# A change to a kernel

A Trainium2 kernel in Tile. Each change is traced through the code before it is run; then its result is given, and at the end why.

## The inputs

From the reference program:

~~~python
D_MODEL = 1024
BATCH = 1
SEQ = 256
DEPTH = 1
CHUNK = 64
N_META = 16
Q_BLOCK = 128
HEAD_DIM = 64
N_HEADS_FOX = 8
N_HEADS_SB = 8
WIDTH_FOX = N_HEADS_FOX * HEAD_DIM
WIDTH_SB = N_HEADS_SB * HEAD_DIM
D_FF = 2816
CONV_WIDTH = 3
EPS = 1e-6
SPLIT_SIZES = (WIDTH_FOX, WIDTH_FOX, WIDTH_FOX, N_HEADS_FOX,
               WIDTH_SB, WIDTH_SB, WIDTH_SB, D_MODEL, D_MODEL)
PROJ_WIDTH = sum(SPLIT_SIZES)
SPLIT_POINTS = tuple(sum(SPLIT_SIZES[:i + 1]) for i in range(len(SPLIT_SIZES) - 1))
PLE_DIM = 256
N_DIFF_HEADS = 8
DIFF_HEAD_DIM = 64
DIFF_V_DIM = 2 * DIFF_HEAD_DIM
N_RET_HEADS = 4
RET_KEY_DIM = 128
RET_VAL_DIM = 2 * RET_KEY_DIM
D_FF_2 = 4 * D_MODEL
RET_CHUNK = 128
DIFF_QK_W = N_DIFF_HEADS * 2 * DIFF_HEAD_DIM
DIFF_V_W = N_DIFF_HEADS * DIFF_V_DIM
RET_QK_W = N_RET_HEADS * RET_KEY_DIM
RET_V_W = N_RET_HEADS * RET_VAL_DIM
D_IN = sum(IN_SPLITS)
_drawn_inputs = setup_inputs
def setup_inputs(seed=0):
    out = dict(first_inputs(seed))
    for name, value in second_inputs(seed + 1).items():
        if name != "x":
            out[name + "_2"] = value
    return out
def setup_inputs(seed=0):
    import zlib
    import numpy as np
    out = dict(_drawn_inputs(seed))
    spreads = {}
    factors = {'conv_b': 3.039,
     'g_mix_2': 5.298,
     'lam_q1_2': 200.0,
     'lam_k1_2': 5.993,
     'lam_q2_2': 40.84,
     'lam_k2_2': 23.877,
     'g_diff_sub_2': 190.3,
     'g_ret_sub_2': 37.996,
     'g_mlp_2': 13.837,
     'g_ple_2': 200.0,
     'w_ple_gate_2': 31.568,
     'p_2': 8.0,
     'w_ple_2': 8.0}
    for name, (base, spread) in spreads.items():
        noise = np.random.default_rng([zlib.crc32(name.encode()), seed]).standard_normal(out[name].shape)
        drawn = base * np.exp(spread * noise) if base else spread * noise
        out[name] = __import__('jax').numpy.asarray(drawn.astype(out[name].dtype))
    for name, factor in factors.items():
        out[name] = (out[name] * factor).astype(out[name].dtype)
    return out
~~~

## The kernel

This version passes the check below. Parts that the changes do not touch are left out, as marked.

~~~python
from contextlib import ExitStack
import numpy as np
import concourse.bass as bass
import concourse.bass_isa as bass_isa
import concourse.tile as tile
from concourse import mybir
from concourse._compat import with_exitstack
F32 = mybir.dt.float32
F32R = mybir.dt.float32r
BF16 = mybir.dt.bfloat16
AF = mybir.ActivationFunctionType
ALU = mybir.AluOpType
AX = mybir.AxisListType
PSUM = bass.MemoryType.PSUM
P = 128
D = 1024
KD = D // P
L1 = 272
T0 = 14
NQ = L1 - T0
N2 = 256
FF1 = 2816
KF1 = FF1 // P
DOWN = ((0, 6), (6, 8), (14, 8))
FF2 = 4096
KF2 = FF2 // P
EPS = 1e-6
NEG = -1.0e30
BIG = 2.0 ** 120
LAM_INIT = 0.2
SLAB = 8 * 264
SIGMOID = "sigmoid_and_others"
EXP_LN = "natural_log_exp_and_others"
AHEAD = 2
RAW = 5
WARM = 10
TOK1 = ((0, 128), (128, 128), (256, 16))
TOKQ = ((0, 86), (86, 86), (172, 86))
TOK2 = ((0, 128), (128, 128))
def f32(ap):
    return ap.bitcast(F32)
class Weights:
    def __init__(self, nc, raw, hi, lo, plan):
        self.nc, self.rawp, self.hip, self.lop = nc, raw, hi, lo
        self.plan = plan
        self.raw, self.parts = {}, {}
        self.loaded = 0
        self.units = 0
        self.todo = []
        self.at = 0
    def load(self, upto):
        while self.loaded < min(upto, 2 * len(self.plan)):
            i, half = divmod(self.loaded, 2)
            src, nk, ncol = self.plan[i]
            k0, k1 = (nk // 2, nk) if half else (0, nk // 2)
            t = self.rawp.tile([P, SLAB // 2], F32, tag="raw", name="raw")
            v = t[:, :(k1 - k0) * ncol].rearrange("p (k c) -> p k c", k=k1 - k0)
            self.nc.sync.dma_start(v, src[k0 * P:k1 * P, :].rearrange("(k p) c -> p k c", p=P))
            self.raw[self.loaded] = t
            self.loaded += 1
    def split_unit(self):
# ... lines 62 to 64 left out
        _, nk, ncol = self.plan[i]
        if half == 0:
            self.parts[i] = (self.hip.tile([P, SLAB], F32R, tag="whi", name="whi"),
                             self.lop.tile([P, SLAB], F32R, tag="wlo", name="wlo"))
# ... lines 69 to 71 left out
        a, b = k0 * ncol, k1 * ncol
        w = self.raw.pop(self.units)[:, :b - a]
        self.nc.scalar.activation(hi[:, a:b], w, AF.Copy)
        self.todo.append((lo[:, a:b], w, hi[:, a:b]))
        self.units += 1
    def finish(self):
        for lo, w, hi in self.todo:
            self.nc.vector.tensor_tensor(lo, w, f32(hi), ALU.subtract)
        self.todo = []
        self.load(self.units + RAW)
    def start(self, n=None):
        lead = self.units - 2 * self.at
        for _ in range(min(2 * AHEAD - lead, n or (2 if lead < 2 else 1))):
            self.split_unit()
    def pump(self, n=None):
        self.start(n)
        self.finish()
    def next(self):
        i = self.at
        while self.units < 2 * (i + 1):
            self.split_unit()
            self.finish()
        self.at = i + 1
        _, nk, ncol = self.plan[i]
        hi, lo = self.parts.pop(i)
        return (hi[:, :nk * ncol].rearrange("p (k c) -> p k c", k=nk),
                lo[:, :nk * ncol].rearrange("p (k c) -> p k c", k=nk))
class Side:
    def __init__(self):
        self.evacs, self.first = [], []
        self.active, self.queue = [], []
        self.clock = 0
        self.due = 0
    def add(self, gen, gap=2.0):
        self.queue.append((gen, gap))
    @staticmethod
    def step(gens):
        keep = []
        for g in gens:
            try:
                next(g)
                keep.append(g)
            except StopIteration:
                pass
        return keep
    def evac(self):
        self.first = self.step(self.first)
        keep = []
        for stage, g in sorted(self.evacs, key=lambda e: e[0]):
            if self.step([g]):
                keep.append((stage + 1, g))
        self.evacs = keep
    def tick(self):
        self.clock += 1
        self.active = self.step(self.active)
        if self.queue and self.clock >= self.due:
            g, gap = self.queue.pop(0)
            self.due = max(self.due + gap, self.clock + gap - 0.75)
            self.active += self.step([g])
    def flush(self):
        while self.evacs:
            self.evac()
    def drain(self):
        while self.queue or self.active:
            self.tick()
# ... lines 137 to 141 left out
):
    nc = tc.nc
    ctx.enter_context(tc.manual_schedule())
    cp = ctx.enter_context(tc.tile_pool(name="const", bufs=1))
    up = ctx.enter_context(tc.tile_pool(name="act", bufs=1))
    rawp = ctx.enter_context(tc.tile_pool(name="rawp", bufs=RAW))
    hip = ctx.enter_context(tc.tile_pool(name="hip", bufs=3))
    lop = ctx.enter_context(tc.tile_pool(name="lop", bufs=3))
    tp = ctx.enter_context(tc.tile_pool(name="tmp", bufs=2))
    sp = ctx.enter_context(tc.tile_pool(name="small", bufs=2))
    mmp = ctx.enter_context(tc.tile_pool(name="mm", bufs=4, space=PSUM))
    atp = ctx.enter_context(tc.tile_pool(name="at", bufs=4, space=PSUM))
    V, A, T, G = nc.vector, nc.scalar, nc.tensor, nc.gpsimd
    w_in, w_in_2 = w_in[0], w_in_2[0]
    plan = []
    def cols(w, c0, n, k0=0, nk=KD):
        plan.append((w[k0 * P:(k0 + nk) * P, c0:c0 + n], nk, n))
    def all_cols(w, c0, width, step=256, nk=KD):
        for c in range(c0, c0 + width, step):
            cols(w, c, step, 0, nk)
# ... lines 162 to 176 left out
        for k, nk in DOWN:
# ... lines 178 to 190 left out
    all_cols(w_ple_gate[0], 0, D)
    ws = Weights(nc, rawp, hip, lop, plan)
    side = Side()
    def unit(tag, dtype=F32, shape=(P, KD, N2)):
        return up.tile(list(shape), dtype, tag=tag, name=tag)
    tab = cp.tile([P, 256], F32, name="tab")
    ident, ntri = tab[:, 0:128], tab[:, 128:256]
    misc = unit("ple", shape=(P, 2048))
    grow = misc[:, 0:512].rearrange("p (a c) -> p a c", a=4)
    gc = cp.tile([P, 256], F32, name="gc")
# ... lines 201 to 209 left out
    A.dma_start(htok2[0:16, :], x0[240:256, :])
    ws.load(1)
    nc.sync.dma_start(htok[16:128, 0, half:], x0[0:112, half:])
    A.dma_start(htok[:, 1, half:], x0[112:240, half:])
    ws.load(RAW)
    A.preload_act_table_set(EXP_LN)
    for r0, ap in ((0, g_mix[0]), (8, g_diff[0]), (9, g_ret[0].rearrange("h (a p) -> (h a p)", p=P)),
# ... lines 217 to 225 left out
    dist = cp.tile([P, 384], F32, name="dist")
    G.dma_start(dist, table[:, 1092:1476])
    bf = cp.tile([8, 1], F32, name="bf")
    G.dma_start(bf, b_forget.rearrange("a h -> h a"))
    lamv = cp.tile([1, 4, 64], F32, name="lamv")
    for i, ap in enumerate((lam_q1, lam_q2, lam_k1, lam_k2)):
        G.dma_start(lamv[:, i, :], ap)
    ones = cp.tile([P, P], F32, name="ones")
    nones = cp.tile([P, P], F32, name="nones")
    trir = cp.tile([P, P], F32R, name="trir")
    ss0 = cp.tile([P, 3], F32, name="ss0")
    epsc = cp.tile([P, 1], F32, name="epsc")
    ccol = cp.tile([P, 3, 8], F32, name="ccol")
    identb = cp.tile([P, P], BF16, name="identb")
    maskb = cp.tile([P, 2, 418], BF16, name="maskb")
# ... lines 241 to 247 left out
    def bank(pool, tag):
        return pool.tile([P, 512], F32, tag=tag, name=tag)
    def at():
        return bank(atp, "at")
    def mm():
        return bank(mmp, "mm")
    def mul(o, a, b):
        V.tensor_tensor(o, a, b, ALU.mult)
    def add(o, a, b):
        V.tensor_tensor(o, a, b, ALU.add)
    def stt(o, a, s, b, op0=ALU.mult, op1=ALU.mult):
        V.scalar_tensor_tensor(out=o, in0=a, scalar=s, in1=b, op0=op0, op1=op1)
    def split(hi, lo, src):
        A.activation(hi, src, AF.Copy)
        V.tensor_tensor(lo, src, f32(hi), ALU.subtract)
    def split_gain(hi, lo, src, g):
        A.activation(hi, src, AF.Identity, scale=g)
        stt(lo, src, g, f32(hi), ALU.mult, ALU.subtract)
    def mm3(ps, sh, sl, mh, ml, first, last, part=None):
        if part != 1:
            T.matmul(ps, sh, mh, start=first, stop=False)
            T.matmul(ps, sl, mh, start=False, stop=False)
        if part != 0:
            T.matmul(ps, sh, ml, start=False, stop=last)
    def feat_tile(ps, W, c, m, X, k, kx, s0, n, first, last, part=None):
        mm3(ps[:m, :n], W[0][:, k, c:c + m], W[1][:, k, c:c + m],
            X[0](kx)[:, s0:s0 + n], X[1](kx)[:, s0:s0 + n], first, last, part)
    def token_tile(ps, X, W, kx, k, t, first, last, part=None):
        ts = slice(t * P, (t + 1) * P)
        hi, lo = X[0](kx)[:, ts], X[1](kx)[:, ts]
        if part != 1:
            T.matmul(ps[:, 0:256], hi, W[0][:, k, :], start=first, stop=False)
            T.matmul(ps[:, 0:256], hi, W[1][:, k, :], start=False, stop=False)
        if part != 0:
            T.matmul(ps[:, 0:256], lo, W[0][:, k, :], start=False, stop=last)
    def chunks(hi, lo):
        return (lambda k: hi[:, k, :]), (lambda k: lo[:, k, :])
    def rstd_narrow(ss, rows, c, invn, cap=False):
        y0 = sp.tile([P, 16], F32, tag="ny", name="ny")[:rows, :c]
        t = sp.tile([P, 16], F32, tag="nt", name="nt")[:rows, :c]
        y = sp.tile([P, 16], F32, tag="nr", name="nr")[:rows, :c]
        hv = sp.tile([P, 16], F32, tag="nh", name="nh")[:rows, :c]
        if cap:
            v = sp.tile([P, 16], F32, tag="nv", name="nv")[:rows, :c]
            keep = sp.tile([P, 16], F32, tag="nk", name="nk")[:rows, :c]
# ... lines 293 to 295 left out
            low = sp.tile([P, 16], F32, tag="nl", name="nl")[:rows, :c]
# ... lines 297 to 299 left out
            A.activation(y0, v, AF.Ln)
            V.tensor_scalar(out=hv, in0=v, scalar1=-0.5, scalar2=None, op0=ALU.mult)
        else:
            A.activation(y0, ss, AF.Ln, bias=epsc[:rows, 0:1], scale=invn)
            V.tensor_scalar(out=hv, in0=ss, scalar1=-0.5 * invn, scalar2=-0.5 * EPS, op0=ALU.mult,
                            op1=ALU.add)
        A.activation(y0, y0, AF.Exp, scale=-0.5)
        if c <= 3:
            for i in range(c):
                stt(t[:, i:i + 1], y0[:, i:i + 1], y0[:, i:i + 1], hv[:, i:i + 1])
        else:
            mul(t, y0, y0)
            mul(t, t, hv)
        stt(y, t, 1.5, y0, ALU.add, ALU.mult)
        if cap:
            mul(y, y, keep)
        return y
    class Sums:
        def __init__(self, toks, count=KD, new=None, acc=False, early=False, mixed=False):
            self.toks, self.left, self.ps, self.new = toks, count, None, new or at
            self.acc, self.early, self.mixed, self.held = acc, early, mixed, None
        def tile(self, n):
            if self.acc and self.held is None:
                self.held = tp_tile("acc", n)
                return self.held
            return tp_tile("sq", n)
        def columns(self, sq):
            first = self.ps is None
            if first:
                self.ps = self.new()
            for i, (t0, n) in enumerate(self.toks):
                T.matmul(self.ps[:n, i:i + 1], sq[:, t0:t0 + n], ones[:, 0:1],
                         start=first and i == 0, stop=self.left == 0, skip_group_check=True)
        def add(self, sq):
            self.left -= 1
            if self.acc and self.left:
                if sq is not self.held:
                    eng = G if self.mixed and self.left % 2 else V
                    eng.tensor_tensor(self.held, self.held, sq, ALU.add)
                if self.left == 1 and self.early:
                    self.columns(self.held)
                return
            if self.acc and not self.early:
                self.columns(self.held)
            self.columns(sq)
        def rstd(self, invn=1.0 / D):
            rows = max(n for _, n in self.toks)
            n = len(self.toks)
            return rstd_narrow(self.ps[:rows, :n], rows, n, invn)
    def bcast(ps, y, toks):
        for i, (t0, n) in enumerate(toks):
            T.matmul(ps[:, t0:t0 + n], y[0:n, i:i + 1].to_broadcast([n, P]), ident[0:n, 0:n],
                     start=True, stop=True)
    def tp_tile(tag, n):
        if tag == "acc":
            return tp.tile([P, NQ], F32, tag="acc", name="acc", bufs=2)[:, :n]
        if n <= L1:
            return tp.tile([P, L1], F32, tag="s", name=tag, bufs=8)[:, :n]
        return tp.tile([P, 418], F32, tag="b", name=tag, bufs=7)[:, :n]
    def period(gen=None, split=True):
        if split:
            ws.start()
        side.evac()
        if gen is not None:
            side.evacs.append((0, gen))
        side.tick()
        if split:
            ws.finish()
    def feat_tiles(slabs, X, s0, n):
        for _ in range(slabs):
            W = ws.next()
            for c in range(0, W[0].shape[2] - W[0].shape[2] % P, P):
                yield lambda ps, k, nk, part=None, W=W, c=c: feat_tile(
                    ps, W, c, P, X, k, k, s0, n, k == 0, k == nk - 1, part)
    def token_tiles(slabs, X):
        for _ in range(slabs):
            W = ws.next()
            for t in range(2):
                yield lambda ps, k, nk, part=None, W=W, t=t: token_tile(
                    ps, X, W, k, k, t, k == 0, k == nk - 1)
    def linear(tiles, nk, evac, wave=0, make=None, sums=None, after=None, settle=9, hold=0, pump=(2, 4)):
        j = 0
        if wave:
            for _ in range(settle):
                if side.evacs:
                    side.evac()
            got = [next(tiles) for _ in range(wave)]
            pss = [mm() for _ in got]
            sqs = []
            for k in range(nk):
                if make is not None:
                    sqs.append(make(k))
                for part in ((0, 1) if make is not None else (None,)):
                    for ps, f in zip(pss, got):
                        f(ps, k, nk, part)
                if sums is not None and k:
                    sums.add(sqs[k - 1])
                if make is None and k in pump:
                    ws.pump(1)
                if k == nk - 2:
                    side.flush()
            if sums is not None:
                sums.add(sqs[nk - 1])
            if after is not None:
                side.first = side.step([after])
            for ps in pss:
                side.evacs.append((0, evac(ps, j)))
                side.tick()
                j += 1
            if after is None:
                side.evac()
                ws.pump()
        for f in tiles:
            ps = mm()
            for k in range(nk):
                f(ps, k, nk)
                if k == 4 and side.first:
                    side.first = side.step(side.first)
            period(evac(ps, j), j + 1 != hold)
            j += 1
    def deep(groups, kall, X, n, evac, hold=False):
        side.flush()
        for g in range(groups):
            pss = [mm(), mm()]
            for k0 in range(0, kall, 8):
                W = ws.next()
                nk = min(8, kall - k0)
                for t in range(2):
                    for k in range(nk):
                        feat_tile(pss[t], W, t * P, P, X, k, k0 + k, 0, n,
                                  k0 + k == 0, k0 + k == kall - 1)
                    last = k0 + nk == kall
                    period(evac(pss[t], 2 * g + t) if last else None,
                           not hold or not last or 2 * g + t + 1 < 2 * groups)
    R = cp.tile([P, KD, NQ], F32, name="R")
    xh = unit("xh", F32R, (P, KD, L1))
    xl = unit("xl", F32R, (P, KD, L1))
    X1 = chunks(xh, xl)
    zb = cp.tile([P, 512], BF16, name="zb")
    V.memset(zb, 0.0)
    ps = mm()
    for _ in range(WARM):
        T.matmul(ps, zb[:, 0:P], zb, start=True, stop=True)
# ... lines 443 to 450 left out
    def head_transpose(k):
        ps = at()
        ks = slice(k * P, (k + 1) * P)
        T.transpose(ps[:, 0:128], htok[:, 0, ks], ident)
        T.transpose(ps[:, 128:256], htok[:, 1, ks], ident)
        T.transpose(ps[:, 256:272], htok2[0:16, ks], ident[0:16, 0:16])
        return ps
    heads = {}
    junk = unit("u3", shape=(P, 2, D))
    def sumsq(o, src, acc):
        V.tensor_tensor_reduce(out=o, in0=src, in1=src, op0=ALU.mult, op1=ALU.add, scale=1.0,
                               scalar=0.0, accum_out=acc)
    sumsq(junk[0:16, 1], htok2[0:16, :], ss0[0:16, 2:3])
    def head_high(k):
        A.activation(xh[:, k, :], heads[k][:, 0:L1], AF.Identity, scale=gc[:, k:k + 1])
    def head_make(k):
# ... lines 467 to 474 left out
        stt(xl[:, k, :], heads[k][:, 0:L1], gc[:, k:k + 1], f32(xh[:, k, :]), ALU.mult, ALU.subtract)
        A.activation(R[:, k, :], heads.pop(k)[:, T0:L1], AF.Copy)
        if k in (0, 4, 6):
            ws.split_unit()
        if k == 7:
            sumsq(junk[:, 1], htok[:, 1, :], ss0[:, 1:2])
            A.activation(junk[:, 0], htok[:, 0, :], AF.Square, accum_out=ss0[:, 0:1])
        if k in (1, 5, 7):
            ws.finish()
    rb = up.tile([P, L1], F32, tag="rbA", name="rb")
    rb8 = up.tile([P, NQ], F32, tag="rbB", name="rb8")
    def first_stats():
        y = rstd_narrow(ss0, P, 3, 1.0 / D)
        yield
        ps = at()
        bcast(ps, y, TOK1)
        A.activation(rb, ps[:, :L1], AF.Copy)
        A.activation(rb8, ps[:, T0:L1], AF.Copy, scale=0.125)
    def set_up():
        A.activation(maskb.rearrange("p a c -> p (a c)"), mask32, AF.Copy)
        A.activation(identb, ident, AF.Copy)
        A.activation(trir, ntri, AF.Copy)
        ps = at()
        T.transpose(ps[:, 32:73], grow[0:41, 1, :], ident[0:41, 0:41])
        T.transpose(ps[:, 73:161], grow[0:88, 2, :], ident[0:88, 0:88])
        T.transpose(ps[:, 161:249], grow[0:88, 3, :], ident[0:88, 0:88])
        A.activation(gc[:, 32:249], ps[:, 32:249], AF.Copy)
        V.tensor_scalar(out=gc[:, 40:41], in0=gc[:, 40:41], scalar1=1.0 - LAM_INIT, scalar2=None,
                        op0=ALU.mult)
        yield
    nlam = cp.tile([P, 1], F32, name="nlam")
    def lam_task():
        t = sp.tile([1, 2, 64], F32, tag="lt", name="lt")
        s = sp.tile([1, 4], F32, tag="ls", name="ls")
        mul(t, lamv[:, 0:2, :], lamv[:, 2:4, :])
        V.tensor_reduce(out=s[:, 0:2], in_=t, axis=AX.X, op=ALU.add)
        A.activation(s[:, 0:2], s[:, 0:2], AF.Exp)
        V.tensor_tensor(s[:, 2:3], s[:, 1:2], s[:, 0:1], ALU.subtract)
        V.tensor_scalar(out=s[:, 3:4], in0=s[:, 2:3], scalar1=-LAM_INIT, scalar2=None, op0=ALU.add)
        yield
        ps = at()
        T.matmul(ps[:, 0:1], ones[0:1, :], s[0:1, 3:4], start=True, stop=True)
        V.tensor_copy(nlam, ps[:, 0:1])
    G_MIX, G_DIFF, G_RET, G_MLP, G_PLE, G_FIN = 32, 40, 41, 49, 57, 65
    CW, CB = (73, 117, 161), 205
    def g1(i):
        return gc[:, i:i + 1]
# ... lines 522 to 527 left out
    def ev_v(ps, c, fox):
        vf = tp_tile("vf", L1)
        mul(vf, ps[:, :L1], rb)
        yield
# ... lines 532 to 537 left out
        if fox:
# ... lines 539 to 541 left out
            A.activation(vext2[:, 2 * c + 1, 64:128], pt[0:16, 320:384], AF.Copy)
        else:
            A.activation(vb[:, :, c * P:(c + 1) * P], v, AF.Copy)
            A.activation(vb2[:, c * P:(c + 1) * P], pt[0:16, 256:384], AF.Copy)
    def ev_f(ps):
        nx = tp_tile("fn", L1)[0:8]
        t = tp_tile("ft", L1)[0:8]
        mul(nx, ps[0:8, :L1], rb[0:8, :])
        V.tensor_scalar(out=nx, in0=nx, scalar1=-1.0, scalar2=bf, op0=ALU.mult, op1=ALU.subtract)
        A.activation(t, nx, AF.Abs)
        A.activation(t, t, AF.Exp, scale=-1.0)
        A.activation(t, t, AF.Ln, bias=1.0)
        yield
        stt(nx, nx, 0.0, t, ALU.max, ALU.add)
        V.tensor_tensor_scan(out=t, data0=nx, data1=nx, initial=0.0, op0=ALU.add, op1=ALU.bypass)
# ... lines 557 to 563 left out
    def ev_k(k):
        def go(ps, c):
            mul(k[:, c, :], ps[:, :L1], rb)
            yield
        return go
    def ev_q(q, task, gap):
        def go(ps, c):
            mul(q[:, c, :], ps[:, :NQ], rb8)
            side.add(task(c), gap)
            yield
        return go
    ROWS = (slice(0, 64), slice(64, 128))
    def scores(S, m, k, q, c):
        for i in range(2):
            T.matmul(S[i][:, 0:418], identb, maskb[:, m, :], start=True, stop=False,
                     skip_group_check=True)
        for o, kk, qq in ((slice(0, 258), slice(0, 128), slice(0, 258)),
                          (slice(258, 402), slice(128, 256), slice(114, 258)),
                          (slice(402, 418), slice(256, 272), slice(242, 258))):
            for i, r in enumerate(ROWS):
                T.matmul(S[i][0:kk.stop - kk.start, o], k[r, c, kk], q[r, c, qq], start=False,
                         stop=kk.stop == 272, skip_group_check=True)
    def fox(c):
        heads = (2 * c, 2 * c + 1)
        S = [at(), at()]
        scores(S, 0, ka, qa, c)
        yield
        mx = []
        for i, h in enumerate(heads):
            m = tp_tile("m", NQ)
            V.tensor_scalar(out=m, in0=S[i][:, 0:258], scalar1=ccol[:, 0, h:h + 1], scalar2=None,
                            op0=ALU.add)
            stt(m[:, 114:258], S[i][:, 258:402], ccol[:, 1, h:h + 1], m[:, 114:258], ALU.add, ALU.max)
            stt(m[:, 242:258], S[i][:, 402:418], ccol[:, 2, h:h + 1], m[:, 242:258], ALU.add, ALU.max)
            mx.append(tp_tile("mx", NQ))
            G.partition_all_reduce(mx[i], m, P, bass_isa.ReduceOp.max)
        yield
        yield
        es = []
        for i, h in enumerate(heads):
            e = tp_tile("e", 418)
            for k, (o, n) in enumerate(((0, 258), (258, 144), (402, 16))):
                stt(e[:, o:o + n], S[i][:, o:o + n], ccol[:, k, h:h + 1], mx[i][:, 258 - n:258],
                    ALU.add, ALU.subtract)
            A.activation(e, e, AF.Exp)
            es.append(e)
        yield
        ps = [at(), at()]
        for i, h in enumerate(heads):
            e = es[i]
            T.matmul(ps[i][:, 0:258], vext[:, 0, h, :], e[:, 0:258], start=True, stop=False,
# ... lines 615 to 619 left out
        yield
        po, pd = tp_tile("po", NQ), tp_tile("pd", NQ)
        for i, r in enumerate(ROWS):
            A.activation(po[r], ps[i][r, :NQ], AF.Copy)
            A.activation(pd[r], ps[i][ROWS[1 - i], :NQ], AF.Copy)
# ... lines 625 to 628 left out
    def sbk(c):
        S = [at(), at()]
# ... lines 631 to 633 left out
        for s in S:
            a = tp_tile("e", 418)
            A.activation(a, s[:, 0:418], AF.Abs)
            A.activation(a, a, AF.Exp, scale=-1.0)
            A.activation(a, a, AF.Ln, bias=1.0)
            stt(a, s[:, 0:418], 0.0, a, ALU.max, ALU.add)
            ah, al = [tp.tile([P, 418], F32R, tag="b", name="sp", bufs=7) for _ in range(2)]
            split(ah, al, a)
            parts.append((a, ah, al))
        yield
        for s, (a, ah, al) in zip(S, parts):
# ... lines 645 to 649 left out
        yield
        es = [tp_tile("p", 418) for _ in S]
        for e, s in zip(es, S):
            A.activation(e, s[:, 0:418], AF.Exp)
        ps = at()
        for o, v, x, first in ((slice(0, 258), lambda hs: vb[:, 0, hs], lambda e: e[:, 0:258], True),
                               (slice(114, 258), lambda hs: vb[:, 1, hs], lambda e: e[:, 258:402], False),
                               (slice(242, 258), lambda hs: vb2[:, hs], lambda e: e[0:16, 402:418], False)):
            for i, r in enumerate(ROWS):
                h = 2 * c + i
                T.matmul(ps[r, o], v(slice(h * 64, h * 64 + 64)), x(es[i]), start=first,
# ... lines 661 to 663 left out
    def va_phase():
        W = None
        for i in range(2):
            units = ws.units
            W = W2 = None
            if i == 0:
                pss = [mm(), mm()]
                ws.split_unit()
                ws.finish()
                for k in range(KD):
                    head_make(k)
                    if k == 0:
                        W = ws.next()
                    for part in range(2):
                        for c in range(2):
                            feat_tile(pss[c], W, c * P, P, X1, k, k, 0, L1, k == 0, k == KD - 1,
                                      part)
                side.first = side.step([first_stats()])
                side.add(set_up())
                side.add(lam_task())
                for c in range(2):
                    side.evacs.append((0, ev_v(pss[c], c, True)))
            else:
                W = ws.next()
                for c in range(2):
                    ps = mm()
                    for k in range(KD):
                        feat_tile(ps, W, c * P, P, X1, k, k, 0, L1, k == 0, k == KD - 1)
                    period(ev_v(ps, 2 + c, True))
        ps = mm()
        for k in range(KD):
            feat_tile(ps, W, 256, 8, X1, k, k, 0, L1, k == 0, k == KD - 1)
        period(ev_f(ps))
    def at_offset(evac, j0):
        return lambda ps, j: evac(ps, j + j0)
    va_phase()
    Oh = unit("u2", F32R, (P, KD, NQ))
    Ol = unit("u3", F32R, (P, KD, NQ))
    for i in (0, 2):
        linear(feat_tiles(1, X1, 0, L1), KD, at_offset(ev_k(ka), i))
        linear(feat_tiles(1, X1, T0, NQ), KD, at_offset(ev_q(qa, fox, 4.0), i))
    linear(feat_tiles(2, X1, 0, L1), KD, ev_k(kb))
    linear(feat_tiles(2, X1, T0, NQ), KD, ev_q(qb, sbk, 3.0))
    linear(feat_tiles(2, X1, 0, L1), KD, lambda ps, c: ev_v(ps, c, False))
    ga = unit("u0", shape=(P, KD, NQ))
    gb = unit("u1", shape=(P, KD, NQ))
    def ev_gate(ps, j):
        mul((ga if j < 8 else gb)[:, j % 8, :], ps[:, :NQ], rbq)
        yield
    linear(feat_tiles(8, X1, T0, NQ), KD, ev_gate)
    side.flush()
    side.drain()
    def sigmoids():
        A.preload_act_table_set(SIGMOID)
        for g in (ga, gb):
            for k in range(0, KD, 2):
                A.activation(g[:, k:k + 2, :], g[:, k:k + 2, :], AF.Sigmoid)
                yield
        A.preload_act_table_set(EXP_LN)
    side.active += side.step([sigmoids()])
    def ev_fox(ps, j):
        mul(ga[:, j, :], ps[:, :NQ], ga[:, j, :])
        yield
    xh = unit("xh", F32R, (P, KD, L1))
    xl = unit("xl", F32R, (P, KD, L1))
    X1 = chunks(xh, xl)
    def ev_mix(ps, j):
        t = tp_tile("t", NQ)
        mul(t, ps[:, :NQ], gb[:, j, :])
        add(t, t, ga[:, j, :])
        A.activation(xh[:, j, 0:NQ], t, AF.Copy)
        yield
        V.tensor_tensor(xl[:, j, 0:NQ], t, f32(xh[:, j, 0:NQ]), ALU.subtract)
    OB = (lambda k: Oh[:, 4 + k, :]), (lambda k: Ol[:, 4 + k, :])
    linear(feat_tiles(2, chunks(Oh, Ol), 0, NQ), 4, ev_fox)
    linear(feat_tiles(2, OB, 0, NQ), 4, ev_mix)
    ptok = unit("u4", shape=(P, 2, 256))
    G.dma_start(ptok, p_2[0, 0].rearrange("(t p) c -> p t c", p=P))
    pwr = unit("u0", shape=(P, 2, D))
    G.dma_start(pwr, w_ple[0].rearrange("(k p) c -> p k c", p=P))
    pwh, pwl = unit("u1", F32R, (P, 2, D)), unit("u2", F32R, (P, 2, D))
    pw = unit("u6", F32R, (P, 4, N2))
    ph, pl = pw[:, 0:2, :], pw[:, 2:4, :]
    raw = unit("u7", shape=(P, KD, NQ))
    def ev_raw(n, sums):
        def go(ps, j):
            sq = sums.tile(n)
            A.activation(sq, ps[:, :n], AF.Square)
            A.activation(raw[:, j, 0:n], ps[:, :n], AF.Copy)
            yield
            sums.add(sq)
        return go
    def p_prep():
        for k in range(2):
            ps = at()
            for t in range(2):
                T.transpose(ps[:, t * P:(t + 1) * P], ptok[:, t, k * P:(k + 1) * P], ident)
            yield
            split(ph[:, k, :], pl[:, k, :], ps[:, 0:N2])
        yield
        for k in range(2):
            split(pwh[:, k, :], pwl[:, k, :], pwr[:, k, :])
            yield
    side.add(p_prep())
    sm = Sums(TOKQ, acc=True, early=True)
    linear(feat_tiles(4, X1, 0, NQ), KD, ev_raw(NQ, sm), wave=3, hold=KD)
    side.drain()
    ple = unit("ple", shape=(P, 2, D))
    def residual(sums, after, toks, off, n, gout, gnext, fill):
        side.evac()
        fill(0)
        side.flush()
        y = sums.rstd()
        ws.start(1)
        fill(1)
        pb = at()
        bcast(pb, y, toks)
        fill(2)
        hi = unit("xh", F32R, (P, KD, L1))
        lo = unit("xl", F32R, (P, KD, L1))
        sqs = {}
        def res(k):
            return R[:, k, off:off + n]
        def normed(k, eng):
            t = tp_tile("t", n)
            stt(t, raw[:, k, 0:n], g1(gout + k), pb[:, :n])
            eng.tensor_tensor(res(k), res(k), t, ALU.add)
        def high(k):
            A.activation(hi[:, k, 0:n], res(k), AF.Identity, scale=g1(gnext + k))
            sqs[k] = after.tile(n)
            A.activation(sqs[k], res(k), AF.Square)
        def make(k):
            if k == 0:
                normed(0, V)
                normed(1, G)
                high(0)
            if k + 2 < KD:
                normed(k + 2, G)
            if k + 1 < KD:
                high(k + 1)
            stt(lo[:, k, 0:n], res(k), g1(gnext + k), f32(hi[:, k, 0:n]), ALU.mult, ALU.subtract)
            if k in (4, 6):
                ws.start(1)
            if k in (1, 5, 7):
                ws.finish()
            if k in (0, 1, 5, 6):
                fill(3)
            return sqs[k]
        return chunks(hi, lo), make
    def next_rstd(sums, n, dst, box, table=None):
        y = box["y"] = sums.rstd()
        if table is not None:
            A.preload_act_table_set(table)
        yield
        ps = at()
        bcast(ps, y, sums.toks)
        for d, s in dst:
            A.activation(d, ps[:, :n], AF.Copy, scale=s)
    def ple_filler(W, stages):
        held = []
        def fill(stage):
            if stage == 3:
                dst, src = held.pop(0)
                A.activation(dst, src, AF.Copy)
                return
            for t, c in stages[stage]:
                ps = at() if len(held) < 3 else mm()
                ts, cs = slice(t * P, (t + 1) * P), slice(c, c + 512)
                for k in range(2):
                    mm3(ps, ph[:, k, ts], pl[:, k, ts], W[0][:, k, cs], W[1][:, k, cs], k == 0, k == 1)
                held.append((ple[:, t, cs], ps))
        return fill
    box = {}
    s1 = Sums(TOKQ, acc=True, mixed=True)
    X2, make = residual(sm, s1, TOKQ, 0, NQ, 8, 16, ple_filler(
        (pwh, pwl), ([(0, 0)], [(0, 512)], [(1, 0), (1, 512)])))
    fh = [unit(f"u{i}", F32R) for i in range(3)]
    fl = [unit(f"u{i + 3}", F32R) for i in range(3)]
    rb2 = up.tile([P, NQ], F32, tag="rbC", name="rb2")
    conv = {}
    def ev_conv(ps, j):
        g, i = divmod(j, 2)
        val = g % 2
        f = 2 * (g // 2) + i
        ch = f + KF1 * val
        ur = tp_tile("ur", NQ)
        mul(ur, ps[:, :NQ], rb2)
        t = tp.tile([P, 418], F32, tag="b", name="cv", bufs=7)[:, :N2]
        A.activation(t, ur[:, 2:258], AF.Identity, bias=g1(CB + ch), scale=g1(CW[2] + ch))
        yield
        stt(t, ur[:, 1:257], g1(CW[1] + ch), t, ALU.mult, ALU.add)
        stt(t, ur[:, 0:256], g1(CW[0] + ch), t, ALU.mult, ALU.add)
        if not val:
            A.activation(t, t, AF.Gelu_apprx_tanh)
            conv[f] = t
            return
        yield
        mul(t, t, conv.pop(f))
        A.activation(fh[f // 8][:, f % 8, :], t, AF.Copy)
        yield
        V.tensor_tensor(fl[f // 8][:, f % 8, :], t, f32(fh[f // 8][:, f % 8, :]), ALU.subtract)
    linear(feat_tiles(KF1, X2, 0, NQ), KD, ev_conv, wave=3, make=make, sums=s1,
           after=next_rstd(s1, NQ, [(rb2, 1.0)], box))
    rawt = unit("u7", shape=(P, 2, D))
    ssf = cp.tile([P, 8], F32, name="ssf")
    FX = (lambda k: fh[k // 8][:, k % 8, :]), (lambda k: fl[k // 8][:, k % 8, :])
    def ev_down(ps, c, t):
        A.activation(rawt[:, t, c * 256:(c + 1) * 256], ps[:, 0:256], AF.Copy)
        A.activation(tp_tile("sq", N2), ps[:, 0:256], AF.Square,
                     accum_out=ssf[:, 4 * t + c:4 * t + c + 1])
        yield
    def down_rstd(t):
        ss = sp.tile([P, 1], F32, tag="sf", name="sf")
        V.tensor_reduce(out=ss, in_=ssf[:, 4 * t:4 * t + 4], axis=AX.X, op=ALU.add)
        return rstd_narrow(ss, P, 1, 1.0 / D)
    def down_scale(t, y):
        for i in range(4):
            seg = rawt[:, t, i * 256:(i + 1) * 256]
            if i % 2:
                A.activation(seg, seg, AF.Copy, scale=y)
            else:
                V.tensor_scalar(out=seg, in0=seg, scalar1=y, scalar2=None, op0=ALU.mult)
    side.flush()
    A.preload_act_table_set(EXP_LN)
    for c in range(4):
        pss = [mm(), mm()]
        for k0, nk in DOWN:
            W = ws.next()
            last = k0 + nk == KF1
            if c == 3 and last:
                ws.start(2)
                ws.finish()
            for t in range(2):
                for k in range(nk):
                    token_tile(pss[t], FX, W, k0 + k, k, t, k0 + k == 0, k0 + k == KF1 - 1)
                if c < 3 or not last:
                    period(ev_down(pss[t], c, t) if last else None)
                    continue
                side.flush()
                next(ev_down(pss[t], c, t))
                if t == 0:
                    down_scale(0, down_rstd(0))
# ... lines 906 to 908 left out
    va = unit("u2", shape=(P, 2, D))
    sqs = unit("u3", shape=(P, 2, KD, P))
    r3 = cp.tile([P, 2], F32, name="r3")
    turned = {}
    def turn_raw(t, i):
        turned[t, i] = at()
        for k in range(4):
            c = (4 * i + k) * P
            T.transpose(turned[t, i][:, k * P:(k + 1) * P], rawt[:, t, c:c + P], ident)
    def res(k, t):
        return R[:, k, 2 + t * P:2 + (t + 1) * P]
    def normed(k, t):
        stt(res(k, t), turned[t, k // 4][:, (k % 4) * P:(k % 4 + 1) * P], g1(24 + k), res(k, t),
            ALU.mult, ALU.add)
    def high(k, t):
        A.activation(hi[:, k, t * P:(t + 1) * P], res(k, t), AF.Identity, scale=g1(G_MIX + k))
    def low(k, t):
        ts = slice(t * P, (t + 1) * P)
        stt(lo[:, k, ts], res(k, t), g1(G_MIX + k), f32(hi[:, k, ts]), ALU.mult, ALU.subtract)
    def squares(t, i):
        A.activation(sqs[:, t, 4 * i:4 * i + 4, :],
                     R[:, 4 * i:4 * i + 4, 2 + t * P:2 + (t + 1) * P], AF.Square)
    def mix_sums(t):
        ps = turned[t] = at()
        for i in range(KD):
            T.matmul(ps[:, 0:1], sqs[:, t, i, :], ones[:, 0:1], start=i == 0, stop=i == KD - 1)
    def mix_rstd(t):
        V.tensor_copy(r3[:, t:t + 1], rstd_narrow(turned[t][:, 0:1], P, 1, 1.0 / D))
    def ev_va(ps, c, t):
        A.activation(va[:, t, c * 256:(c + 1) * 256], ps[:, 0:256], AF.Identity, scale=r3[:, t:t + 1])
        yield
    W = [ws.next(), ws.next()]
    wave = [[mm(), mm()], [mm(), mm()]]
    turn_raw(0, 0)
    turn_raw(0, 1)
    y = None
    for t in range(2):
# ... lines 946 to 948 left out
        for k in range(KD):
# ... lines 950 to 956 left out
            if t == 0:
                if k == 1:
                    y = down_rstd(1)
                if k == 2:
                    down_scale(1, y)
            elif k in (2, 5):
                ws.start(1)
            elif k in (4, 7):
                ws.finish()
            for part in range(2):
                for c in range(2):
                    token_tile(wave[t][c], X3, W[c], k, k, t, k == 0, k == KD - 1, part)
            if t == 0 and k in (4, 5):
                turn_raw(1, k - 4)
            if t == 1 and k == 0:
                mix_sums(0)
            if t == 1 and k == 3:
                mix_rstd(0)
            if t == 1 and k == 5:
                next(ev_va(wave[0][0], 0, 0))
                next(ev_va(wave[0][1], 1, 0))
    Rx = R[:, :, 2:258]
    rb3 = up.tile([P, N2], F32, tag="rbA", name="rb3")
    rbn = up.tile([P, N2], F32, tag="rbB", name="rbn")
    rbk = up.tile([P, N2], F32, tag="rbC", name="rbk")
# ... lines 982 to 987 left out
    ya = None
    def ev_to(dst, scale, j0=0, task=None):
        def go(ps, j):
            mul(dst[:, j0 + j, :], ps[:, :N2], scale)
            if task is not None:
                side.add(task(j0 + j), 3.0)
            yield
        return go
    def ev_tokens(dst):
        def go(ps, j):
            c, t = divmod(j, 2)
            A.activation(dst[:, t, c * 256:(c + 1) * 256], ps[:, 0:256], AF.Identity,
                         scale=r3[:, t:t + 1])
            yield
        return go
    ssd = cp.tile([P, 16], F32, name="ssd")
    ssr = cp.tile([P, 8], F32, name="ssr")
    def diff(h):
        al = tp_tile("al", 384)
        A.activation(al, dist, AF.Copy, scale=float(2.0 ** -(h + 1)))
        S = [at(), at()]
# ... lines 1009 to 1012 left out
        yield
        nl = [tp_tile("nl", 384), tp_tile("nl", 384)]
        st = sp.tile([P, 8], F32, tag="st", name="st")
        for c in range(2):
            for t, (a, b) in enumerate(((0, 128), (128, 384))):
                i = 2 * c + t
                V.tensor_tensor_reduce(out=nl[c][:, a:b], in0=S[c][:, a:b], in1=al[:, a:b],
# ... lines 1020 to 1024 left out
        rs = sp.tile([P, 4], F32, tag="rs", name="rs")
        V.reciprocal(rs, st[:, 4:8])
        V.tensor_scalar(out=rs[:, 2:4], in0=rs[:, 2:4], scalar1=nlam, scalar2=None, op0=ALU.mult)
        for t, (a, b) in enumerate(((0, 128), (128, 384))):
            V.tensor_scalar(out=nl[1][:, a:b], in0=nl[1][:, a:b], scalar1=rs[:, 2 + t:3 + t],
                            scalar2=None, op0=ALU.mult)
# ... lines 1031 to 1034 left out
        yield
        aT = tp_tile("aT", 384)
        A.activation(aT, pt[:, 0:384], AF.Copy)
        ps = at()
# ... lines 1039 to 1043 left out
        A.activation(ya[:, :, hs], ps[:, 0:256].rearrange("p (t c) -> p t c", t=2), AF.Copy)
        sq = tp_tile("sq", N2)
        V.tensor_scalar(out=sq, in0=ps[:, 0:256], scalar1=-2.0 ** 64, scalar2=2.0 ** 64, op0=ALU.max,
                        op1=ALU.min)
        yield
        for t in range(2):
            cs = slice(t * P, (t + 1) * P)
            A.activation(sq[:, cs], sq[:, cs], AF.Square, scale=2.0 ** -4,
                         accum_out=ssd[:, 2 * h + t:2 * h + t + 1])
    def scaled(y, r):
        for t in range(2):
            V.tensor_scalar(out=y[:, t, :], in0=y[:, t, :], scalar1=r[:, t:t + 1], scalar2=None,
                            op0=ALU.mult)
    def diff_norm():
        y = rstd_narrow(ssd, P, 16, 2.0, cap=True)
        yield
        ps = {}
        for i in range(10):
# ... lines 1062 to 1067 left out
            if i > 1:
                h = i - 2
                split_gain(yah[:, h, :], yal[:, h, :], ps.pop(i - 1)[:, 0:N2], g1(G_DIFF))
            yield
    def ret_norm():
        for _ in range(3):
# ... lines 1074 to 1076 left out
        for k in range(KD):
            t = tp_tile("t", N2)
            A.activation(t, gr[:, k, :], AF.Sigmoid)
            mul(gr[:, k, :], gr[:, k, :], t)
# ... lines 1081 to 1083 left out
        ps = {}
        for i in range(6):
# ... lines 1086 to 1093 left out
            if i > 1:
                src = ps.pop(i - 1)
                for e in range(2):
                    k = 2 * i - 4 + e
                    t = tp_tile("t", N2)
                    stt(t, src[:, e * N2:(e + 1) * N2], g1(G_RET + k), gr[:, k, :])
                    split(yrh[:, k, :], yrl[:, k, :], t)
            yield
    def ret(h):
        dec = tp_tile("dec", 384)
        G.dma_start(dec, table[:, 1476 + 384 * h:1860 + 384 * h])
        S = at()
        T.matmul(S[:, 0:256], kr[:, h, 0:128], qr[:, h, :], start=True, stop=True)
        T.matmul(S[:, 256:384], kr[:, h, 128:256], qr[:, h, 128:256], start=True, stop=True)
        yield
        s = tp_tile("e", 418)[:, :384]
        mul(s, S[:, 0:384], dec)
        yield
        ps = at()
# ... lines 1113 to 1118 left out
        for t in range(2):
            A.activation(tp_tile("sq", N2), ps[:, t * N2:(t + 1) * N2], AF.Square,
                         accum_out=ssr[:, 2 * h + t:2 * h + t + 1])
        yield
    def mix_rows():
        ps = at()
        bcast(ps, r3, TOK2)
        for dst, scale in ((rbn, -0.125), (rb3, 1.0), (rbk, 128.0 ** -0.5)):
            A.activation(dst, ps[:, :N2], AF.Copy, scale=scale)
        yield
    W = None
    for j in range(4):
        c, t = divmod(j + 4, 2)
        W = W if t else ws.next()
        ps = mm()
# ... lines 1134 to 1171 left out
    def ev_brd(ps, j):
        mul(gate_a[:, j, :], ps[:, :N2], gate_a[:, j, :])
        yield
# ... lines 1175 to 1180 left out
    def ev_brr(ps, j):
        t = tp_tile("t", NQ)[:, :N2]
        mul(t, ps[:, :N2], gate_r[:, j, :])
        add(t, t, gate_a[:, j, :])
        A.activation(mh[:, j, 0:N2], t, AF.Copy)
        yield
        V.tensor_tensor(ml[:, j, 0:N2], t, f32(mh[:, j, 0:N2]), ALU.subtract)
# ... lines 1188 to 1191 left out
    def ev_x(hi, lo, scale, gain, sums, turn=None):
        def go(ps, j):
# ... lines 1194 to 1201 left out
            sq = sums.tile(N2)
# ... lines 1203 to 1210 left out
    linear(feat_tiles(4, chunks(mh, ml), 0, N2), KD, ev_x(xh, xl, None, G_MLP, s2), wave=3)
    gh = [unit(f"u{i}", F32R) for i in (0, 1, 2, 4)]
    gl = [unit(f"u{i}", F32R) for i in (6, 7)]
    rbs = up.tile([P, N2], F32, tag="rbA", name="rbs")
    def ev_ff1(ps, j):
        t = tp_tile("t", NQ)[:, :N2]
        A.activation(t, ps[:, :N2], AF.Relu)
        hi, lo = gh[j // 8][:, j % 8, :], gl[j // 8][:, j % 8, :]
        mul(t, t, t)
        A.activation(hi, t, AF.Copy)
        yield
        V.tensor_tensor(lo, t, f32(hi), ALU.subtract)
    side.evac()
    gl += [unit(t, F32R, (P, KD, L1))[:, :, 0:N2] for t in ("xh", "xl")]
    linear(feat_tiles(16, chunks(xh, xl), 0, N2), KD, ev_ff1, wave=3, settle=0)
    side.flush()
    def square_rb():
        yield from next_rstd(s2, N2, [(rbs, 1.0)], box)
        mul(rbs, rbs, rbs)
# ... lines 1230 to 1233 left out
    def turn(j, r):
        if j == 0:
            ob.extend([at() for _ in range(4)])
        for t in range(2):
            T.transpose(ob[2 * t + j // 4][:, (j % 4) * P:(j % 4 + 1) * P], r[:, t * P:(t + 1) * P],
                        ident)
# ... lines 1240 to 1246 left out
    ssp = cp.tile([P, 8], F32, name="ssp")
    def gate_rstd():
        box["y"] = s3.rstd()
        A.preload_act_table_set(SIGMOID)
        yield
    def ev_ple_gate(ps, j):
        c, t = divmod(j, 2)
        cs = slice(c * 256, (c + 1) * 256)
# ... lines 1255 to 1262 left out
        sq = tp_tile("sq", N2)
# ... lines 1264 to 1268 left out
    linear(token_tiles(4, chunks(xh2, xl2)), KD, ev_ple_gate, wave=3, settle=0, after=gate_rstd())
    for _, gen in side.evacs:
        for _ in gen:
            pass
    ss = sp.tile([P, 2], F32, tag="sf", name="sf")
    V.tensor_reduce(out=ss, in_=ssp.rearrange("p (t c) -> p t c", t=2), axis=AX.X, op=ALU.add)
    y = rstd_narrow(ss, P, 2, 1.0 / D)
    for i in range(4):
        t, cs = i // 2, slice((i % 2) * 512, (i % 2 + 1) * 512)
# ... lines 1278 to 1299 left out
_INS = ['x', 'meta_tokens', 'norm_gains', 'w_in', 'b_forget', 'w_o_fox', 'w_o_sb', 'w_out', 'w_up',
# ... lines 1301 to 1303 left out
_OUTS = [((1, 256, 1024), 'float32')]
def kernel(**inputs):
# ... lines 1306 to 1312 left out
    for name in _INS:
        a = np.ascontiguousarray(inputs[name])
        arrays[f"in_{name}_dram"] = a
        args.append(nc.dram_tensor(f"in_{name}_dram", a.shape, _mybir.dt.from_np(a.dtype), kind="ExternalInput").ap())
    for i, (shape, dtype) in enumerate(_OUTS):
        dt = _mybir.dt.from_np(np.dtype(dtype))
        args.append(nc.dram_tensor(f"out_{i}_dram", shape, dt, kind="ExternalOutput").ap())
# ... lines 1320 to 1324 left out
~~~

## The check

Each version is built for the chip and then run in the instruction-level simulator with its race detector on. The run must end, and the outputs must be finite and agree with the reference within bounds. A version can fail by a data race, a semaphore race, a deadlock, NaN or inf, wrong values, a read of memory that it has not written, or a refusal by the build. The simulator fills memory that was never written with NaN and refuses most reads of bytes that still belong to an earlier tile. Tile gives a tile its slot at its first write; tiles of one tag take their slots in the order in which the code first writes them, while other ready work may be reordered; a deadlock over slots is found when the kernel is built.

## Change 1, to the kernel above

~~~diff
--- before.py
+++ after.py
@@ -333,9 +333,10 @@
         def add(self, sq):
             self.left -= 1
             if self.acc and self.left:
-                if sq is not self.held:
-                    eng = G if self.mixed and self.left % 2 else V
-                    eng.tensor_tensor(self.held, self.held, sq, ALU.add)
+                if self.mixed and self.left % 2 == 0:
+                    self.columns(sq)
+                elif sq is not self.held:
+                    add(self.held, self.held, sq)
                 if self.left == 1 and self.early:
                     self.columns(self.held)
                 return
@@ -377,7 +378,7 @@
             for t in range(2):
                 yield lambda ps, k, nk, part=None, W=W, t=t: token_tile(
                     ps, X, W, k, k, t, k == 0, k == nk - 1)
-    def linear(tiles, nk, evac, wave=0, make=None, sums=None, after=None, settle=9, hold=0, pump=(2, 4)):
+    def linear(tiles, nk, evac, wave=0, make=None, sums=None, after=None, settle=9, hold=0, pump=(2, 4), late=0):
         j = 0
         if wave:
             for _ in range(settle):
@@ -402,6 +403,7 @@
                 sums.add(sqs[nk - 1])
             if after is not None:
                 side.first = side.step([after])
+            ws.pump(late) if late else None
             for ps in pss:
                 side.evacs.append((0, evac(ps, j)))
                 side.tick()
@@ -766,19 +768,18 @@
             yield
     side.add(p_prep())
     sm = Sums(TOKQ, acc=True, early=True)
-    linear(feat_tiles(4, X1, 0, NQ), KD, ev_raw(NQ, sm), wave=3, hold=KD)
+    linear(feat_tiles(4, X1, 0, NQ), KD, ev_raw(NQ, sm), wave=3)
     side.drain()
     ple = unit("ple", shape=(P, 2, D))
     def residual(sums, after, toks, off, n, gout, gnext, fill):
         side.evac()
-        fill(0)
+        fill(2)
         side.flush()
         y = sums.rstd()
-        ws.start(1)
-        fill(1)
+        fill(6)
         pb = at()
         bcast(pb, y, toks)
-        fill(2)
+        fill(7)
         hi = unit("xh", F32R, (P, KD, L1))
         lo = unit("xl", F32R, (P, KD, L1))
         sqs = {}
@@ -790,7 +791,7 @@
             eng.tensor_tensor(res(k), res(k), t, ALU.add)
         def high(k):
             A.activation(hi[:, k, 0:n], res(k), AF.Identity, scale=g1(gnext + k))
-            sqs[k] = after.tile(n)
+            sqs[k] = after.tile(n) if k % 2 == 0 else tp_tile("sq", n)
             A.activation(sqs[k], res(k), AF.Square)
         def make(k):
             if k == 0:
@@ -802,12 +803,12 @@
             if k + 1 < KD:
                 high(k + 1)
             stt(lo[:, k, 0:n], res(k), g1(gnext + k), f32(hi[:, k, 0:n]), ALU.mult, ALU.subtract)
-            if k in (4, 6):
+            if k == 4:
                 ws.start(1)
-            if k in (1, 5, 7):
+            if k == 6:
                 ws.finish()
-            if k in (0, 1, 5, 6):
-                fill(3)
+            if k:
+                fill(2 if k < 3 else 1)
             return sqs[k]
         return chunks(hi, lo), make
     def next_rstd(sums, n, dst, box, table=None):
@@ -819,24 +820,25 @@
         bcast(ps, y, sums.toks)
         for d, s in dst:
             A.activation(d, ps[:, :n], AF.Copy, scale=s)
-    def ple_filler(W, stages):
-        held = []
-        def fill(stage):
-            if stage == 3:
-                dst, src = held.pop(0)
-                A.activation(dst, src, AF.Copy)
-                return
-            for t, c in stages[stage]:
-                ps = at() if len(held) < 3 else mm()
+    def ple_products():
+        for t in range(2):
+            for c in (0, 512):
+                ps = at()
                 ts, cs = slice(t * P, (t + 1) * P), slice(c, c + 512)
                 for k in range(2):
-                    mm3(ps, ph[:, k, ts], pl[:, k, ts], W[0][:, k, cs], W[1][:, k, cs], k == 0, k == 1)
-                held.append((ple[:, t, cs], ps))
-        return fill
+                    for i, (a, b) in enumerate(((ph, pwh), (pl, pwh), (ph, pwl))):
+                        T.matmul(ps, a[:, k, ts], b[:, k, cs], start=k == 0 and i == 0,
+                                 stop=k == 1 and i == 2)
+                        if k == 1 and i == 2:
+                            A.activation(ple[:, t, cs], ps, AF.Copy)
+                        yield
+    products = ple_products()
+    def fill(n):
+        for _ in range(n):
+            next(products, None)
     box = {}
     s1 = Sums(TOKQ, acc=True, mixed=True)
-    X2, make = residual(sm, s1, TOKQ, 0, NQ, 8, 16, ple_filler(
-        (pwh, pwl), ([(0, 0)], [(0, 512)], [(1, 0), (1, 512)])))
+    X2, make = residual(sm, s1, TOKQ, 0, NQ, 8, 16, fill)
     fh = [unit(f"u{i}", F32R) for i in range(3)]
     fl = [unit(f"u{i + 3}", F32R) for i in range(3)]
     rb2 = up.tile([P, NQ], F32, tag="rbC", name="rb2")
@@ -863,7 +865,7 @@
         yield
         V.tensor_tensor(fl[f // 8][:, f % 8, :], t, f32(fh[f // 8][:, f % 8, :]), ALU.subtract)
     linear(feat_tiles(KF1, X2, 0, NQ), KD, ev_conv, wave=3, make=make, sums=s1,
-           after=next_rstd(s1, NQ, [(rb2, 1.0)], box))
+           after=next_rstd(s1, NQ, [(rb2, 1.0)], box), late=1)
     rawt = unit("u7", shape=(P, 2, D))
     ssf = cp.tile([P, 8], F32, name="ssf")
     FX = (lambda k: fh[k // 8][:, k % 8, :]), (lambda k: fl[k // 8][:, k % 8, :])
~~~

### Trace

1. Hunks in order.
 - `Sums.add`: with `mixed`, even `left` sends the square to `self.columns(sq)` (PE, one `at` bank). Odd `left` adds on V through `add(...)`.
 - `linear`: new `late=0`, and `ws.pump(late) if late else None` after the `after` step.
 - `ev_raw` linear: loses `hold=KD`.
 - `residual`: fills become 2, 6, 7, and `ws.start(1)` goes.
 - `high`: `tp_tile("sq", n)` for odd k.
 - `make`: one start at k=4, one finish at k=6, `fill(2 if k < 3 else 1)` for k≥1.
 - `ple_filler` becomes the generator `ple_products`. All four products use tag `at`, and none uses `mm`.
 - The conv linear gets `late=1`.

2. Name check. Inside method `Sums.add`, does the bare `add(self.held, self.held, sq)` resolve to the method itself? Class scope is not searched from a method body, so it reaches `def add(o, a, b)` of the kernel, defined earlier, which runs V `tensor_tensor`. `fill`, `products` and `ple_products` are defined before `residual(...)` runs. `ph`, `pl`, `pwh`, `pwl` are bound before the generator starts.

3. Sums by hand, s1, count 8.
 - sqs[0]: left 7, odd, `sq is self.held` (made by `after.tile`, tag acc), nothing is issued.
 - sqs[1]: left 6, `columns`, `self.ps = self.new()`, start on i=0.
 - sqs[2]: left 5, V add into held.
 - sqs[3]: columns. sqs[4]: add. sqs[5]: left 2, columns. sqs[6]: left 1, add.
 - sqs[7]: left 0, `columns(held)` then `columns(sq)`.
 Held therefore carries 0, 2, 4, 6 and PE adds 1, 3, 5, 7. Each square is counted once.

4. Does the single start flag suffice for three columns? Every TOKQ piece is 86 rows, so each touches quadrants 0 to 2. The Trainium skill's PSUM page says `first_mm` clears the bits of the whole bank over those quadrants, and a later matmul without it overwrites clear columns and adds to set ones. Columns 1 and 2 of the first call overwrite, later calls add, and no second start lands in that bank. The group staying open over other matmuls is harmless, since those go to other banks. The first reader is `sums.rstd()`, after the last add.

5. Could held be read before it is complete? The V add of sqs[6] comes at loop k=7, and `columns(held)` comes in the add after the loop. Tile orders PE behind V by that tile. Removing G from the chain leaves no orphan, since the chain's waits are derived from tile accesses.

6. Product generator count. Each product yields 6 times, so four give 24. Calls: 2+6+7=15 in `residual`. In `make`, k=1 and 2 give 4, and k=3..7 give 5. The total is 24, so the last `next` reaches the 24th matmul, and its activation stands before that yield. All four quarters of `ple` are written. Start is at k=0,i=0 and stop at k=1,i=2; the operand pairs (ph,pwh), (pl,pwh), (ph,pwl) are the three of the old `mm3`.

7. `at` banks, 4 slots. First-write order:
 - sm.ps, p0 (their mutual order does not matter), p1 (7th matmul, in `fill(6)`), pb.
 - p2 (13th, in `fill(7)`): takes the slot of p0 or sm.ps. p0's copy is issued at matmul 6, and sm.ps is read in `rstd_narrow`, both earlier in code.
 - p3 (19th, in make(2): calls 16,17 in make(1), 18,19 in make(2)): pb and p2 are live, p1 was copied at matmul 12.
 - s1.ps at loop k=2, after make(2): live are pb, p3, p2 with its copy already issued. That makes four.
 - The bcast bank in `next_rstd`: pb ended with normed(7) in make(5), p3 with call 24.
 No first write waits on an instruction issued after it. `mm` now holds only the three wave banks of four.

8. Weight slabs, 3 slots each of whi and wlo. Would an early split wait on a slab the wave still reads, with ACT blocked ahead of `high`? The printed `start` caps lead at 4. For the `ev_raw` linear, assume the steady lead 4 before: two `next` give 0, pumps at k=2 and 4 give 2, the pump after the wave gives 3, j=3 gives 4, `next` gives 2, j=4 and 5 give 4, `next` gives 2, j=6 gives 3, and j=7 (no hold now) gives 4. Formerly j=7 left 3 and `ws.start(1)` in `residual` made 4. The conv wave begins at the same count, live r3, f0, f1.

9. Conv wave: two `next`, lead 0, f0 and f1 live. make(4) starts one unit, f2's first half, in the third slot, r3's, whose readers are issued. There is no split at 6, and nothing touches a fourth slab while the wave runs. `ws.pump(1)` after the wave splits f2's second half: lead 2, the old value. The first period then opens f3 in f0's slot, with all wave matmuls already issued. The ring does not close into a cycle.

10. `todo` bookkeeping: j=7's `ws.finish()` empties it before `residual`; the unit of k=4 is finished at k=6; the late pump both starts and finishes. `load(self.units + RAW)` follows each finish, so five raw halves stay ahead and each raw tile's last reader precedes its successor's load. Dropping the finishes at k=1, 5, 7 strands nothing.

11. Tag `s`, 8 slots. Each make writes one `t` and one `sq`. An odd square is read by PE at loop k+1, while its slot comes round about four trips later. ACT waits only on older PE work. `high(0)` still comes first, so acc is claimed by k=0.

12. Tags u0, u1, u2: fh is created by `unit(...)` before the make-time fills read `pwh` and `pwl`. Could fh steal those bytes? The slot is given at the first write. fh[0] is written in ev_conv after the wave, and fh[1], fh[2] only from f=8 and 16. All 24 product matmuls are issued by make(7). What closes this one is the first write's position. `pwh`, `pwl`, `ph`, `pl` are complete before the first fill, as `side.drain()` exhausts `p_prep`.

13. `ple` reuses misc's slot, now first written in `fill(6)`. The printed misc readers, in `set_up`, were issued long before. An ACT copy out of PSUM into F32 SBUF is legal.

14. s2 and s3 are built in lines left out. The changed `add` handles parity the same way for 8 squares if one of them is mixed, and is V-only as before otherwise. `split_unit` and `rstd_narrow` are partly unseen but unchanged.

15. Weighing: no fault was found. The riskiest new access is the PE column sum into s1.ps, opened at k=2 among four `at` banks. It is closed by `first = self.ps is None` with a single start, and by p1's copy preceding p3. The forecast is that it passes.

Verdict before the run: it passes the check (chance of passing: 90 in 100).

### Result

The version passed the check.

## Why change 1 passed

A near version read memory that it had not written, or went out of bounds:

~~~text
RuntimeError: Attempt to read data for sbuf tensor ple_2626 (id: 267) accessed memory that's uninitialized
~~~

From that version to this one:

~~~diff
--- before.py
+++ after.py
@@ -830,6 +830,7 @@
                         T.matmul(ps, a[:, k, ts], b[:, k, cs], start=k == 0 and i == 0,
                                  stop=k == 1 and i == 2)
+                        if k == 1 and i == 2:
+                            A.activation(ple[:, t, cs], ps, AF.Copy)
                         yield
-                A.activation(ple[:, t, cs], ps, AF.Copy)
     products = ple_products()
     def fill(n):
~~~

The tightest place is the end of `ple_products`. It advances only when `fill` calls `next(products, None)`. Each product takes 6 yields, so four products hold 24.

The calls are `fill(2)`, `fill(6)` and `fill(7)`, which make 15. `fill(2 if k < 3 else 1)` adds 4 at k=1 and 2, and 5 at k=3 to 7. The total is exactly 24, and the generator is never resumed a 25th time.

In this version `A.activation(ple[:, t, cs], ps, AF.Copy)` stands under `if k == 1 and i == 2:` before `yield`. The 24th call therefore issues both the last matmul and its copy, and all four parts of `ple` are written.

In the near version the copy stood after the loops, behind the sixth yield. The first three copies were issued by the next product's first call. The fourth needed call 25, so `ple[:, 1, 512:1024]` was never written. The message names `ple_2626` as uninitialized. It names neither the reader nor the region; the reader is likely in the later PLE code, which is partly left out.

The rule comes from the code: generator statements after a yield run only at the following `next`. The message shows that the checker refuses the read.

The new column sums hold as well. `first = self.ps is None` gives one start in the bank, and later columns find their bits clear, as the Trainium skill's PSUM page states.

On a chip. No chip run of this version is shown, and a pass in the simulator leaves that open.

The trace in hindsight. Step 6 decided it: it counted 24 calls and saw that "its activation stands before that yield", which is exactly the line where the near version differs.

Step 11 is false in "Each make writes one `t` and one `sq`". `make(0)` writes three `t` tiles, one acc tile and one `sq`; makes 1 to 5 write one of each; `make(6)` writes only an `sq`; `make(7)` writes neither. It is also false in "ACT waits only on older PE work": slots of tag `s` are also read by V, for the even squares, and by G, for `t`. Neither changes the outcome.

Step 8 assumed a starting lead of 4. Step 14 rested on left-out lines for `s2` and `s3`. The pass shows that neither hid a fault the checker reports; it does not show that the lead was 4.

To carry over. When straight-line work is moved into a generator driven by a fixed number of `next` calls, count the calls against the yields, and check that the final write stands before the last yield reached.
